# A change to a kernel

A Trainium2 kernel in Tile. Each change is traced through the code before it is run; then its result is given, and at the end why.

## The inputs

From the reference program:

~~~python
D_MODEL = 1024
BATCH = 1
SEQ = 256
DEPTH = 1
GRID_W = 64
CTX_LEN = 256
HEAD_DIM = 64
A_HEADS = 8
A_KV_HEADS = 2
A_GROUP = A_HEADS // A_KV_HEADS
A_WIDTH = A_HEADS * HEAD_DIM
B_HEADS = 4
B_V_DIM = 2 * HEAD_DIM
B_WIDTH = B_HEADS * B_V_DIM
N_BRANCH = 2
A_Q_COLS = A_HEADS * HEAD_DIM
A_KV_COLS = A_KV_HEADS * HEAD_DIM
B_QK_COLS = B_HEADS * 2 * HEAD_DIM
IN_SPLIT = [A_Q_COLS, A_KV_COLS, A_KV_COLS, B_QK_COLS, B_QK_COLS, B_WIDTH, D_MODEL, D_MODEL]
IN_COLS = sum(IN_SPLIT)
IN_OFFSETS = [int(v) for v in np.cumsum(IN_SPLIT)[:-1]]
ROPE_THETA = 10000.0
AXIS_PAIRS = HEAD_DIM // 4
Q_BLOCK = 128
N_EXPERTS = 32
TOP_K = 4
D_EXPERT = D_MODEL
SWIGLU_LIMIT = 7.0
SWIGLU_ALPHA = 1.702
MOE_BLOCK = 128
N_MOD = 6
EPS = 1e-6
SUBLN_EPS = 1e-5
N_HEADS_SB = 8
N_HEADS_FOX = 8
N_HEADS_MOBA = 8
BRANCH_WIDTH = 8 * HEAD_DIM
N_BRANCH_2 = 3
D_FF = 4 * D_MODEL
MOBA_BLOCK = 256
MOBA_TOPK = 3
MOBA_Q_CHUNK = 32
RMS_EPS = 1e-6
NEG_INF = -1e30
FORGET_BIAS_INIT = 2.0
def setup_inputs(seed=0):
    out = dict(first_inputs(seed))
    for name, value in second_inputs(seed + 1).items():
        if name != "x":
            out[name + "_2"] = value
    return out
def setup_inputs(seed=0):
    import zlib
    import numpy as np
    out = dict(_drawn_inputs(seed))
    spreads = {}
    factors = {'norm_attn': 4.557,
     'q_norm_a': 8.0,
     'k_norm_a': 8.0,
     'q_norm_b': 6.902,
     'k_norm_b': 7.443,
     'lambda_q1': 4.374,
     'lambda_q2': 181.104,
     'lambda_k2': 4.676,
     'subln_b': 3.871,
     'router_b': 3.994,
     'b_gate': 8.0,
     'b_up': 8.0,
     'b_down': 8.0,
     'norm_mix_2': 4.473,
     'norm_mlp_2': 9.299,
     'norm_final_2': 19.997}
    for name, (base, spread) in spreads.items():
        noise = np.random.default_rng([zlib.crc32(name.encode()), seed]).standard_normal(out[name].shape)
        drawn = base * np.exp(spread * noise) if base else spread * noise
        out[name] = __import__('jax').numpy.asarray(drawn.astype(out[name].dtype))
    for name, factor in factors.items():
        out[name] = (out[name] * factor).astype(out[name].dtype)
    return out
~~~

## The kernel

This version passes the check below. Parts that the changes do not touch are left out, as marked.

~~~python
from contextlib import ExitStack
import numpy as np
import concourse.bass as bass
import concourse.tile as tile
from concourse import mybir
F32 = mybir.dt.float32
F32R = mybir.dt.float32r
BF = mybir.dt.bfloat16
I32 = mybir.dt.int32
U32 = mybir.dt.uint32
AF = mybir.ActivationFunctionType
OP = mybir.AluOpType
AX = mybir.AxisListType
PSUM = bass.MemoryType.PSUM
D = 1024
T = 256
NE = 32
CAP = 64
NPAIR = NE // 2
SLOTS = 12
EXTRA = 3
def host_constants():
# ... lines 23 to 39 left out
    moe = np.concatenate([iota, eid, base], axis=1)
    after = (p[:, None] > p[None, :]).astype(np.float32)
# ... lines 42 to 51 left out
    return {
        "k_ident": ident,
        "k_rope": np.ascontiguousarray(rope, dtype=np.float32),
        "k_moe": np.ascontiguousarray(moe, dtype=np.float32),
# ... lines 56 to 64 left out
def build(tc, I, out, dbg=None, stop=None):
# ... lines 66 to 68 left out
    def pool(name, bufs=1, st=None, **kw):
        return (st or es).enter_context(tc.tile_pool(name=name, bufs=bufs, **kw))
# ... lines 71 to 74 left out
    def dump(key, ap):
        if dbg and key in dbg:
            nc.sync.dma_start(out=dbg[key], in_=ap)
# ... lines 78 to 81 left out
    small = pool("small", bufs=4)
    whp = pool("whp", bufs=3)
    ring = pool("ring", bufs=SLOTS)
    psp = pool("psp", bufs=8, space=PSUM)
    def bank(which="a", dt=F32, shape=(128, 512)):
        return psp.tile(list(shape), dt, name="bank_" + which, tag="bank")
# ... lines 88 to 93 left out
    def add(key, src, view=None):
        def load(t):
            nc.sync.dma_start(out=t[:, :].rearrange("p (k n) -> p k n", n=src.shape[2]), in_=src)
        specs.append((key, load))
    def add_cols(key, w, c0, ada=(0, 0)):
        src = feat(w, c0, 512)
        for h in range(2):
            add((key, h), src[:, 4 * h:4 * h + 4])
            add_ada(ada[h])
            ada_after[(key, h)] = ada[h]
    def add_rows(key, w, r0):
        src = w[r0:r0 + 512].rearrange("(k p) n -> p k n", p=128)
        for h in range(2):
            add((key, h), src[:, 2 * h:2 * h + 2])
    ada_src = [sl["w_ada"][:, 2048 * g:2048 * g + 2048].rearrange("(k p) n -> p k n", p=128) for g in range(3)]
    ada_todo = [(g, k) for g in (1, 2) for k in range(8)]
    def add_ada(n):
        for _ in range(n):
# ... lines 112 to 114 left out
    def add_oab(key, c0):
# ... lines 116 to 122 left out
        specs.append(((key, 0), load))
        add((key, 1), ob[:, c0:c0 + 512].rearrange("(i p) n -> p i n", p=128))
# ... lines 125 to 152 left out
    for p in range(NPAIR + 1):
        if p < NPAIR:
            add_exp("gate", p, 0)
            add_exp("up", p, 0)
        if p > 0:
            add_exp("down", p - 1, 0)
            add_exp("down", p - 1, 1)
        if p < NPAIR:
            add_exp("gate", p, 1)
            add_exp("up", p, 1)
    for n, c0 in (("a", 0), ("b", 1536), ("c", 3080)):
        add_cols(("k2", n), sl["w_in_2"], c0 + 512)
# ... lines 165 to 182 left out
    def fill():
        while len(live) < room[0] and nxt[0] < len(specs):
            key, load = specs[nxt[0]]
            nxt[0] += 1
            src = ring
            if extra and len(in_extra) < EXTRA and key[0] in ("gate", "up", "down"):
                src = extra[0]
                in_extra.add(key)
            live[key] = src.tile([128, 2048], F32, name="w", tag="w")
            load(live[key])
    def free(key):
        live.pop(key)
        in_extra.discard(key)
# ... lines 196 to 199 left out
    def big(name):
        return ring.tile([128, 2048], F32, name=name, tag="w")
    def big3(name, a):
        return big(name).rearrange("p (a b) -> p a b", a=a)
    dense_keys = ["qa", "kva", "kb", "qb", "vb"] + [("g1", c) for c in range(4)] + [("oab", 0), ("oab", 1), ("wo", 0), ("wo", 1)]
    n1 = 4 * len(dense_keys)
    for n in "abc":
        dense_keys += [("k2", n), ("q2", n), ("v2", n)]
# ... lines 208 to 215 left out
    quarters = []
    half_order = [("qa", 0), ("kva", 0), ("qa", 1), ("kva", 1)]
    for key, hq in half_order + [(key, h) for key in dense_keys[2:] for h in range(2)]:
        for q in (2 * hq, 2 * hq + 1):
            if key == "kva":
                quarters.append(((key, 0), q * 512, 512, q == 3))
            else:
                quarters.append(((key, q // 2), (q % 2) * 1024, 1024, q % 2 == 1))
    split = {}
    nsplit = [0]
    limit = [n1]
    def ensure_split(upto):
        while nsplit[0] < min(upto, limit[0]):
            i = nsplit[0]
            key, o, n, last = quarters[i]
            if key not in live:
                break
            t = live[key]
            wh = whp.tile([128, 1024], F32, name="wh", tag="wh")
            S.activation(r32(wh[:, :n]), t[:, o:o + n], AF.Copy)
            wl = whp.tile([128, 1024], F32, name="wl", tag="wl")
            V.tensor_tensor(r32(wl[:, :n]), t[:, o:o + n], wh[:, :n], op=OP.subtract)
            split[i] = (wh[:, :n], wl[:, :n])
            nsplit[0] += 1
            if last:
                free(key)
    qi = [0]
    bg = []
    def pump(n=1):
        for _ in range(n):
            if bg:
                bg.pop(0)()
    def flush():
        while bg:
            bg.pop(0)()
    def next_quarter(key):
        i = qi[0]
        assert quarters[i][0][0] == key
        ensure_split(i + 3)
        return split.pop(i)
    ada_step = []
    def done_quarter():
        key = quarters[qi[0]][0]
        last = quarters[qi[0]][3]
        qi[0] += 1
        if last:
            for _ in range(ada_after.get(key, 0)):
                ada_step[0]()
    def mm3(o, sh, sl_, mh, ml, first, last):
        PE.matmul(o, r32(sh), r32(mh), start=first, stop=False)
        PE.matmul(o, r32(sh), r32(ml), start=False, stop=False)
        PE.matmul(o, r32(sl_), r32(mh), start=False, stop=last)
    def dense_tok(key, stats, ps, n, steps=1, qs=range(4), packed=False):
        for q in qs:
            wh, wl = next_quarter(key)
            wh = wh.rearrange("p (k n) -> p k n", n=n)
            wl = wl.rearrange("p (k n) -> p k n", n=n)
            kq = wh.shape[1]
            for ti, (hi, lo) in enumerate(stats):
                for k in range(kq):
                    j = q * kq + k
                    mm3(ps[ti], hi(j), lo(j), wh[:, k], wl[:, k], j == 0 and not (packed and ti % 2),
# ... lines 278 to 285 stand in the diff
            for m in range(4):
                for k in range(2):
                    j = 2 * q + k
                    o = ps[m // 2][:, m % 2]
                    c = slice(128 * m, 128 * m + 128)
                    PE.matmul(o, r32(wh[:, k, c]), r32(hi[:, j]), start=j == 0 and m % 2 == 0, stop=False)
                    PE.matmul(o, r32(wh[:, k, c]), r32(lo[:, j]), start=False, stop=False)
                    PE.matmul(o, r32(wl[:, k, c]), r32(hi[:, j]), start=False, stop=j == 7 and m % 2 == 1)
            done_quarter()
            pump(steps)
    def rsqrt(ss, n, scale, eps, out=None):
        dims = [128] + list(n if isinstance(n, tuple) else (n,))
        def tl(nm, dt=F32):
            return small.tile(dims, dt, name=nm, tag=f"{nm}{len(dims)}")
        m, i, y, t = tl("rs_m"), tl("rs_i", I32), tl("rs_y"), tl("rs_t")
        V.tensor_scalar(out=m, in0=ss, scalar1=scale, scalar2=eps, op0=OP.mult, op1=OP.add)
        V.tensor_scalar(out=i, in0=m.bitcast(I32), scalar1=1, scalar2=None, op0=OP.logical_shift_right)
        V.tensor_scalar(out=y.bitcast(I32), in0=i, scalar1=-1.0, scalar2=float(0x5F3759DF), op0=OP.mult, op1=OP.add)
        V.tensor_scalar(out=m, in0=m, scalar1=-0.5, scalar2=None, op0=OP.mult)
        if n == 2:
            o = out if out is not None else y
            for k in range(3):
                for c in range(2):
                    c = slice(c, c + 1)
                    V.scalar_tensor_tensor(out=t[:, c], in0=y[:, c], scalar=y[:, c], in1=m[:, c], op0=OP.mult,
                                           op1=OP.mult)
                for c in range(2):
                    c = slice(c, c + 1)
                    V.scalar_tensor_tensor(out=(o if k == 2 else y)[:, c], in0=t[:, c], scalar=1.5, in1=y[:, c],
                                           op0=OP.add, op1=OP.mult)
            return o
        for _ in range(3):
            V.tensor_tensor(t, y, y, op=OP.mult)
            V.tensor_tensor(t, t, m, op=OP.mult)
            V.scalar_tensor_tensor(out=y, in0=t, scalar=1.5, in1=y, op0=OP.add, op1=OP.mult)
        return y
    x_sb = keep.tile([128, 2, D], F32, name="x_sb")
    ident = keep.tile([128, 128], F32, name="ident")
    ones = keep.tile([128, 128], F32, name="ones")
    cols = keep.tile([128, 96], F32, name="cols")
    mod = keep.tile([128, 3, 4, 4, 2], F32, name="mod")
    gm_b = keep.tile([128, D], F32, name="gm_b")
    kc = keep.tile([128, 256], F32, name="kc")
    iota, eid, ebase = kc[:, 0:64], kc[:, 64:160], kc[:, 160:256]
    kh = keep.tile([128, 512], BF, name="kh")
# ... lines 331 to 335 left out
    def part_sq(parts, tt, h, src):
        junk = whp.tile([128, 1024], F32, name="junk", tag="wh")
        S.activation(junk[:, :src.shape[1]], src, AF.Square, accum_out=parts[:, tt, h:h + 1])
    def new_parts():
        return small.tile([128, 2, 2], F32, name="parts", tag="parts")
    def part_rstd(parts, out=None):
        ss = small.tile([128, 2], F32, name="ss", tag="ss")
        V.tensor_tensor(ss, parts[:, :, 0], parts[:, :, 1], op=OP.add)
# ... lines 344 to 348 left out
    def feat_split(g, gcol, hi, lo):
        ps = bank("a", shape=(128, 2, T))
        transposed(ps, 2 * g, x_sb)
        for j in (2 * g, 2 * g + 1):
            aj = gcol[:, j:j + 1]
            S.activation(r32(hi[:, j]), ps[:, j % 2], AF.Copy, scale=aj)
            V.scalar_tensor_tensor(out=r32(lo[:, j]), in0=ps[:, j % 2], scalar=aj, in1=hi[:, j],
                                   op0=OP.mult, op1=OP.subtract)
    def row_rstd(src):
        ss = small.tile([128, 2], F32, name="ss", tag="ss")
        for tt in range(2):
# ... lines 360 to 362 left out
    def feat_norm(xn, a, b, hi, lo, tmp_pool, groups, eng):
        for g in groups:
            ps = bank("a", shape=(128, 2, T))
            transposed(ps, 2 * g, xn)
            for j in (2 * g, 2 * g + 1):
                tmp = tmp_pool.tile([128, T], F32, name="fn_t", tag="fn_t")
                last = S.activation(r32(hi[:, j]), ps[:, j % 2], AF.Identity, bias=b[:, j:j + 1],
# ... lines 370 to 372 left out
                eng.tensor_tensor(r32(lo[:, j]), tmp, hi[:, j], op=OP.subtract)
# ... lines 374 to 379 left out
    def split_out(hi, lo, src, scale=None):
        if scale is None:
            S.activation(r32(hi), src, AF.Copy)
            V.tensor_tensor(r32(lo), src, hi, op=OP.subtract)
        else:
            S.activation(r32(hi), src, AF.Copy, scale=scale)
            V.scalar_tensor_tensor(out=r32(lo), in0=src, scalar=scale, in1=hi, op0=OP.mult, op1=OP.subtract)
    def body():
        S.preload_act_table_set("exp_and_others")
        ph = phase()
        p1 = pool("p1", st=ph)
        pp = pool("pp", bufs=2, st=ph)
        hi_t = p1.tile([128, 8, T], F32, name="hi_t")
        lo_t = p1.tile([128, 8, T], F32, name="lo_t")
        rwa = p1.tile([128, 8, 32], F32, name="rwa")
        rbr = p1.tile([1, 32], F32, name="rbr")
        xc = big3("xc", 2)
        rows = p1.tile([96, 128], F32, name="rows")
        nc.sync.dma_start(out=x_sb, in_=sl["x"].rearrange("(t p) d -> p t d", p=128))
# ... lines 399 to 414 left out
        ps = bank("b")
        PE.transpose(ps[:, :96], rows, ident[:96, :96])
        V.tensor_copy(cols, ps[:, :96])
# ... lines 418 to 420 left out
        S.activation(sg, cols[:, 0:16], AF.Exp, scale=-1.0)
        V.tensor_scalar(out=sg, in0=sg, scalar1=1.0, scalar2=None, op0=OP.add)
        V.reciprocal(sg, sg)
        for r in range(2):
            V.tensor_tensor(ada_s[:, :, r], cols[:, 8 * r:8 * r + 8], sg[:, 8 * r:8 * r + 8], op=OP.mult)
        xn = big3("xn", 2)
        rx = row_rstd(x_sb)
        for tt in range(2):
            G.tensor_scalar(out=xn[:, tt], in0=x_sb[:, tt], scalar1=rx[:, tt:tt + 1], scalar2=1.0,
# ... lines 430 to 444 left out
        def ada_first(s):
# ... lines 446 to 462 left out
            for f in range(2):
                b0 = 48 + 8 * f + 4 * s
                V.tensor_tensor(mod0[:, f, 4 * s:4 * s + 4].rearrange("p (q i) r -> p q i r", q=2), v[:, f, :, :, 0:2],
                                cols[:, b0:b0 + 4].rearrange("p (q i) -> p q i", q=2).unsqueeze(3)
                                .to_broadcast([128, 2, 2, 2]), op=OP.add)
            js = slice(4 * s, 4 * s + 4)
            for r in range(2):
                V.scalar_tensor_tensor(out=ab[:, 2 * r, js], in0=mod0[:, 1, js, r], scalar=1.0,
                                       in1=cols[:, 16 + 4 * s:20 + 4 * s], op0=OP.add, op1=OP.mult)
                V.tensor_copy(ab[:, 2 * r + 1, js], mod0[:, 0, js, r])
        def ada_one():
# ... lines 474 to 489 left out
            bias = cols[:, 48 + 16 * g:64 + 16 * g].rearrange("p (c i) -> p i c", c=4)
# ... lines 491 to 510 left out
        chi = big3("chi", 8)
        clo = big3("clo", 8)
        set_room(6)
        last = feat_norm(xn, ab[:, 0], ab[:, 1], hi_t, lo_t, small, (0, 1), V)
        with tc.issue_after(last.ins):
            rc = row_rstd(xc)
        for tt in range(2):
            G.tensor_scalar(out=xc[:, tt], in0=xc[:, tt], scalar1=rc[:, tt:tt + 1], scalar2=1.0,
                            op0=OP.mult, op1=OP.mult)
        def stat(hi, lo, tt):
            s = slice(128 * tt, 128 * tt + 128)
            return (lambda j: hi[:, j, s], lambda j: lo[:, j, s])
        tiles4 = [stat(hi_t, lo_t, 0), stat(hi_t, lo_t, 1), stat(chi, clo, 0), stat(chi, clo, 1)]
        tiles2 = tiles4[:2]
        kva = big("kva")
        va = kva[:, 0:512].rearrange("p (k n) -> p k n", k=4)
        ka_t = kva[:, 512:1024]
        vb = big3("vb", 4)
        kb_t = big3("kb_t", 4)
        qq = big("qq").rearrange("p (w i t) -> p w i t", w=2, i=4)
# ... lines 531 to 537 left out
        def rope_apply(src, nh, k, tt, dst, vw=None, pd=None):
# ... lines 539 to 623 left out
        ya = big("ya").rearrange("p (w i t) -> p w i t", w=2, i=4)
# ... lines 625 to 678 left out
        def attend_b():
            units = [(h, qt) for h in range(4) for qt in range(2)]
            st = {}
            def score(u, m):
# ... lines 683 to 687 left out
                if m == 0:
                    st[u] = (pr, rl)
                else:
                    p0, r0 = st[u]
                    G.tensor_scalar(out=pr, in0=pr, scalar1=rl, scalar2=nlam, op0=OP.mult, op1=OP.mult)
                    V.scalar_tensor_tensor(out=p0, in0=p0, scalar=r0, in1=pr, op0=OP.mult, op1=OP.add)
                    st[u] = p0
            def trans(u):
                h, qt = units[u]
                pr = st.pop(u)
# ... lines 698 to 702 left out
                st[u] = at_
            def pv(u):
                h, qt = units[u]
                at_ = st.pop(u)
# ... lines 707 to 722 left out
            def fin1():
                yb_sb = late["sb"]
                late["yb"] = big("yb").rearrange("p (w i t) -> p w i t", w=2, i=4)
# ... lines 726 to 744 left out
        psq = [bank("a") for _ in range(2)]
        dense_tok("qa", tiles2, psq, 512, qs=(0, 1))
        feat_norm(xc, ab[:, 2], ab[:, 3], chi, clo, small, (0, 1), G)
        pk = [bank("a") for _ in range(2)]
        ps = [pk[ti // 2][:, 256 * (ti % 2):256 * (ti % 2) + 256] for ti in range(4)]
        dense_tok("kva", tiles4, ps, 256, qs=(0, 1), packed=True)
        ada_first(1)
        feat_norm(xn, ab[:, 0], ab[:, 1], hi_t, lo_t, small, (2, 3), V)
        dense_tok("qa", tiles2, psq, 512, qs=(2, 3))
# ... lines 754 to 757 left out
        bg.extend(f[2:])
        dense_tok("kva", tiles4, ps, 256, qs=(2, 3), packed=True)
        flush()
        for tt in range(4):
# ... lines 762 to 765 left out
        bg.extend(f[4:])
        ps = [bank("a") for _ in range(4)]
# ... lines 768 to 772 left out
        bg.extend(f[4:])
        ps = [bank("a") for _ in range(2)]
# ... lines 775 to 779 left out
        bg.extend(f[2:])
        ps = [bank("a") for _ in range(4)]
        dense_tok("vb", tiles4, ps, 512)
        flush()
        for tt in range(4):
# ... lines 785 to 811 left out
        for nm in ("b_gate", "b_up"):
            o = b3[nm]
            t = big("bt")
# ... lines 815 to 824 left out
        tg = [big3(f"tg{k}", 8) for k in range(2)]
        bg.extend(attend_a())
        bg.extend(attend_b())
        for c in range(4):
            ps = [bank("a", shape=(128, 2, T)) for _ in range(2)]
            dense_feat(("g1", c), hi_t, lo_t, ps, steps=3)
# ... lines 831 to 842 left out
        for h in range(2):
            pso = [bank("a", shape=(128, 2, T)) for _ in range(2)]
            psq = [bank("b", shape=(128, 2, T)) for _ in range(2)]
            key = ("oab", h)
            for q in range(4):
                wh, wl = next_quarter(key)
# ... lines 849 to 861 left out
            for b in range(2):
                j = 4 * h + 2 * b
                m1 = pp.tile([128, 2, T], F32, name="m1", tag="pexp")
                m2 = pp.tile([128, 2, T], F32, name="m2", tag="pexp1")
                V.scalar_tensor_tensor(out=m1, in0=tg[0][:, j:j + 2], scalar=1.0, in1=pso[b], op0=OP.add, op1=OP.mult)
                V.scalar_tensor_tensor(out=m2, in0=tg[1][:, j:j + 2], scalar=1.0, in1=psq[b], op0=OP.add, op1=OP.mult)
                V.tensor_tensor(m1, m1, m2, op=OP.add)
                split_out(hi_t[:, j:j + 2], lo_t[:, j:j + 2], m1, 0.5)
        V.scalar_tensor_tensor(out=v42(abm[:, 0]), in0=mod_vec(4, 0), scalar=1.0, in1=v42(cols[:, 24:32]),
                               op0=OP.add, op1=OP.mult)
        V.tensor_copy(v42(abm[:, 1]), mod_vec(3, 0))
        V.tensor_tensor(rwa, rw, abm[:, 0].unsqueeze(2).to_broadcast([128, 8, 32]), op=OP.mult)
        shb = whp.tile([128, 8, 128], F32, name="shb", tag="wl")
        V.tensor_copy(shb, abm[:, 1].unsqueeze(2).to_broadcast([128, 8, 128]))
        ps = bank("b", shape=(128, 32))
        PE.matmul(ps, ones[0:1, :], rbr, start=True, stop=False)
        for j in range(8):
            PE.matmul(ps, shb[:, j], rw[:, j], start=False, stop=j == 7)
        V.tensor_copy(rbb, ps)
        parts = new_parts()
        pl = bank("b", shape=(128, 2, 32))
        def router(h):
            xt = whp.tile([128, 4, T], F32, name="xt", tag="wh")
            def t(b):
                def run():
                    ps = bank("b", shape=(128, 2, T))
                    transposed(ps, 4 * h + 2 * b, x_sb)
                    (V.tensor_copy if b else S.copy)(xt[:, 2 * b:2 * b + 2], ps)
                return run
            def m():
                for k in range(4):
                    j = 4 * h + k
                    for tt in range(2):
                        PE.matmul(pl[:, tt], xt[:, k, 128 * tt:128 * tt + 128], rwa[:, j],
                                  start=j == 0 and tt == 0, stop=j == 7 and tt == 1)
            return [t(0), t(1), m]
        for h in range(2):
            ps = [bank("a") for _ in range(2)]
            dense_tok(("wo", h), tiles2, ps, 512)
            for tt in range(2):
                s = slice(512 * h, 512 * h + 512)
                m1 = pp.tile([128, 512], F32, name="m1", tag="pexp")
                V.tensor_tensor(m1, ps[tt], ga_b[:, s], op=OP.mult)
                V.tensor_tensor(x_sb[:, tt, s], x_sb[:, tt, s], m1, op=OP.add)
                part_sq(parts, tt, h, x_sb[:, tt, s])
            bg.extend(router(h))
        flush()
        dump("x1", x_sb)
# ... lines 910 to 919 stand in the diff
        m2 = pool("m2", bufs=2, st=ph)
        extra.append(pool("more", bufs=EXTRA, st=ph))
        set_room(SLOTS + EXTRA)
        rr = m1.tile([128, 2], F32, name="rr")
        part_rstd(parts, rr)
        lg = m1.tile([128, 2, 32], F32, name="lg")
        for tt in range(2):
            V.scalar_tensor_tensor(out=lg[:, tt], in0=pl[:, tt], scalar=rr[:, tt:tt + 1], in1=rbb,
                                   op0=OP.mult, op1=OP.add)
        mx = m1.tile([128, 2, 8], F32, name="tmx")
        ix = m1.tile([128, 2, 8], U32, name="tix")
        xf = m1.tile([128, 2, 8], F32, name="txf")
        pr = m1.tile([128, 2, 4], F32, name="tpr")
        sm = m1.tile([128, 2, 2], F32, name="tsm")
        eq = m2.tile([128, 2, 4, 32], F32, name="teq", tag="sc")
        wt = m1.tile([128, 2, 32], F32, name="wt")
        for tt in range(2):
            V.max(out=mx[:, tt], in_=lg[:, tt])
        V.tensor_tensor(pr, mx[:, :, 0:4], mx[:, :, 0:1].to_broadcast([128, 2, 4]), op=OP.subtract)
        S.activation(pr, pr, AF.Exp)
        for tt in range(2):
            V.max_index(out=ix[:, tt], in_max=mx[:, tt], in_values=lg[:, tt])
        V.tensor_copy(xf, ix)
        V.tensor_tensor(eq, iota[:, :32].unsqueeze(1).unsqueeze(1).to_broadcast([128, 2, 4, 32]),
                        xf[:, :, 0:4].unsqueeze(3).to_broadcast([128, 2, 4, 32]), op=OP.is_equal)
        sel_b = m1.tile([128, 2, 32], BF, name="sel_b")
        with nc.allow_low_precision(reason="at most one of the four is 1, the others are 0"):
            V.tensor_reduce(out=sel_b, in_=eq.rearrange("p t k e -> p t e k"), axis=AX.X, op=OP.add)
        pp_ = bank("b", shape=(128, 2, 32))
        PE.matmul(pp_[:, 0], strict_b, sel_b[:, 0], start=True, stop=True)
        PE.matmul(pp_[:, 1], ones_b, sel_b[:, 0], start=True, stop=False)
        PE.matmul(pp_[:, 1], strict_b, sel_b[:, 1], start=False, stop=True)
        pos = m1.tile([128, 2, 32], F32, name="pos")
        V.scalar_tensor_tensor(out=pos, in0=pp_, scalar=1.0, in1=sel_b, op0=OP.add, op1=OP.mult)
        V.tensor_scalar(out=pos, in0=pos, scalar1=-1.0, scalar2=None, op0=OP.add)
        def token_weights():
            V.tensor_reduce(out=sm[:, :, 0], in_=pr, axis=AX.X, op=OP.add)
            V.reciprocal(sm[:, :, 1], sm[:, :, 0])
            V.tensor_tensor(pr, pr, sm[:, :, 1:2].to_broadcast([128, 2, 4]), op=OP.mult)
            V.tensor_tensor(eq, eq, pr.unsqueeze(3).to_broadcast([128, 2, 4, 32]), op=OP.mult)
            V.tensor_reduce(out=wt, in_=eq.rearrange("p t k e -> p t e k"), axis=AX.X, op=OP.add)
            dump("wt", wt)
            t = m1.tile([128, 2, 32], F32, name="w3t")
            V.tensor_copy(w3[:, :, 0], wt)
            V.tensor_tensor(t, wt, w3[:, :, 0], op=OP.subtract)
# ... lines 965 to 978 left out
        def prep2(p):
# ... lines 980 to 982 left out
            for g in range(8 // n):
                ps = bank("a", shape=(128, n, 2 * CAP))
                for k in range(n):
                    j = n * g + k
                    for tt in range(2):
                        PE.matmul(ps[:, k], x_sb[:, tt, 128 * j:128 * j + 128],
# ... lines 989 to 1035 left out
        acc = [[bank("b") for _ in range(2)] for _ in range(2)]
# ... lines 1037 to 1048 left out
        for tt in range(2):
# ... lines 1050 to 1053 left out
        def expert_mm(nm, p, h, lhs, bias):
            ps = bank("a")
            if bias is not None:
                PE.matmul(ps, sel3[:, 2 * p:2 * p + 2].rearrange("p e s -> p (e s)"),
                          b3[bias][:, 512 * h:512 * h + 512], start=True, stop=False)
            for jh in range(2):
                w = [live[(nm, p, h, jh, ab)].rearrange("p (j n) -> p j n", j=4) for ab in range(2)]
                for jj in range(4):
                    j = 4 * jh + jj
                    for ab in range(2):
                        PE.matmul(ps[64 * ab:64 * ab + 64], lhs(j, ab), w[ab][:, jj],
                                  start=bias is None and j == 0, stop=j == 7)
                for ab in range(2):
                    free((nm, p, h, jh, ab))
            return ps
        def xg_of(p):
            xg = pairs[p]["xg"]
            return lambda j, ab: xg[:, j, 64 * ab:64 * ab + 64]
        def gate(p, h):
            ps = expert_mm("gate", p, h, xg_of(p), "b_gate")
            gs = whp.tile([128, 1024], F32, name="gs", tag="wh")
            g_, s_ = gs[:, 0:512], gs[:, 512:1024]
            V.tensor_scalar(out=g_, in0=ps, scalar1=7.0, scalar2=None, op0=OP.min)
            S.activation(s_, g_, AF.Sigmoid, scale=1.702)
            V.tensor_tensor(g_, g_, s_, op=OP.mult)
            state["g", p, h] = g_
        def up(p, h):
            ps = expert_mm("up", p, h, xg_of(p), "b_up")
            u_ = m2.tile([128, 512], F32, name="e2", tag="e2")
            V.tensor_scalar(out=u_, in0=ps, scalar1=7.0, scalar2=-7.0, op0=OP.min, op1=OP.max)
            V.scalar_tensor_tensor(out=u_, in0=u_, scalar=1.0, in1=state.pop(("g", p, h)), op0=OP.add, op1=OP.mult)
            state["a", p, h] = u_
        def trans(p, h):
            a = state.pop(("a", p, h))
            if h == 0:
                state["at", p] = m2.tile([128, 8, 128], F32, name="at", tag="at")
            ps = bank("a", shape=(128, 4, 128))
            for i in range(4):
                PE.transpose(ps[:, i], a[:, 128 * i:128 * i + 128], ident)
            S.copy(state["at", p][:, 4 * h:4 * h + 4], ps)
        def down(p, h):
            at_ = state["at", p]
            ps = expert_mm("down", p, h, lambda j, ab: at_[:, j, 64 * ab:64 * ab + 64], None)
            ws = pairs[p]["ws"]
            y = whp.tile([128, 1024], F32, name="y", tag="wl")
# ... lines 1099 to 1107 stand in the diff
                    PE.matmul(acc[tt][h], st_, r32(yh), start=False, stop=False)
                    PE.matmul(acc[tt][h], st_, r32(yl), start=False, stop=p == NPAIR - 1)
        it = m1.tile([128, 1], F32, name="it")
        G.memset(it, 0.0)
        def overflow():
            nv = nc.values_load(nov[0:1, 0:1], min_val=0, max_val=16)
            with tc.For_i(0, nv, 1):
                oh = m1.tile([128, 96], F32, name="oh")
                eb = m1.tile([128, 8], F32, name="eb")
                V.scalar_tensor_tensor(out=oh, in0=oidx, scalar=it, in1=ov, op0=OP.is_equal, op1=OP.mult)
                jk = m1.tile([128, 96], F32, name="jk")
                V.scalar_tensor_tensor(out=jk, in0=oh, scalar=1.0, in1=eid, op0=OP.mult, op1=OP.mult,
                                       accum_out=eb[:, 0:1])
                V.scalar_tensor_tensor(out=jk, in0=oh, scalar=1.0, in1=ebase, op0=OP.mult, op1=OP.mult,
                                       accum_out=eb[:, 1:2])
                V.tensor_scalar(out=it, in0=it, scalar1=1.0, scalar2=None, op0=OP.add)
                ei = m1.tile([1, 1], I32, name="ei")
                V.tensor_copy(ei, eb[0:1, 0:1])
                ev = nc.sync.value_load(ei[0:1, 0:1], min_val=0, max_val=NE - 1)
                one = m1.tile([128, 32], F32, name="one")
                V.tensor_scalar(out=one, in0=iota[:, :32], scalar1=eb[:, 0:1], scalar2=None, op0=OP.is_equal)
                jk2 = m1.tile([128, 32], F32, name="jk2")
                for tt in range(2):
                    V.scalar_tensor_tensor(out=jk2, in0=one, scalar=1.0, in1=pos[:, tt], op0=OP.mult, op1=OP.mult,
                                           accum_out=eb[:, 2 + tt:3 + tt])
                    V.scalar_tensor_tensor(out=jk2, in0=one, scalar=1.0, in1=wt[:, tt], op0=OP.mult, op1=OP.mult,
                                           accum_out=eb[:, 4 + tt:5 + tt])
                    V.tensor_scalar(out=eb[:, 2 + tt:3 + tt], in0=eb[:, 2 + tt:3 + tt], scalar1=eb[:, 1:2], scalar2=None,
                                    op0=OP.subtract)
                gr = m2.tile([128, 2, CAP], F32, name="gr", tag="gr")
                gw = m2.tile([128, 2, CAP], F32, name="gw", tag="gb")
                for tt in range(2):
                    V.tensor_scalar(out=gr[:, tt], in0=iota, scalar1=eb[:, 2 + tt:3 + tt],
                                    scalar2=rr[:, tt:tt + 1], op0=OP.is_equal, op1=OP.mult)
                    V.tensor_scalar(out=gw[:, tt], in0=iota, scalar1=eb[:, 2 + tt:3 + tt],
                                    scalar2=eb[:, 4 + tt:5 + tt], op0=OP.is_equal, op1=OP.mult)
                ps = bank("a", shape=(128, 8, CAP))
                for j in range(8):
                    for tt in range(2):
                        PE.matmul(ps[:, j], x_sb[:, tt, 128 * j:128 * j + 128], gr[:, tt], start=tt == 0, stop=tt == 1)
                xo = m2.tile([128, 8, CAP], F32, name="xo", tag="xg")
                V.tensor_tensor(xo, ps, abm[:, 0].unsqueeze(2).to_broadcast([128, 8, CAP]), op=OP.mult)
                V.tensor_tensor(xo, xo, abm[:, 1].unsqueeze(2).to_broadcast([128, 8, CAP]), op=OP.add)
                sw = m2.tile([64, T], F32, name="sw", tag="gr")
                ps = bank("a", shape=(64, T))
# ... lines 1153 to 1162 left out
                            j = 2 * q + k
                            PE.matmul(ps, lhs(j), w[:, k], start=j == 0, stop=j == 7)
                    return ps
                def block_bias(nm, h):
                    t = whp.tile([64, 512], F32, name="bb", tag="wl")
                    nc.sync.dma_start(out=t, in_=sl[nm][bass.ds(ev, 1), 512 * h:512 * h + 512].to_broadcast([64, 512]))
                    return t
                ato = m2.tile([128, 8, CAP], F32, name="ato", tag="at")
                for h in range(2):
                    ps = block_mm("gate", lambda j: xo[:, j], h)
                    bt = block_bias("b_gate", h)
                    g_ = m2.tile([64, 512], F32, name="e2", tag="e2")
                    V.tensor_tensor(g_, ps, bt, op=OP.add)
                    V.tensor_scalar(out=g_, in0=g_, scalar1=7.0, scalar2=None, op0=OP.min)
                    s_ = whp.tile([64, 512], F32, name="s_", tag="wl")
                    S.activation(s_, g_, AF.Sigmoid, scale=1.702)
                    V.tensor_tensor(g_, g_, s_, op=OP.mult)
                    ps = block_mm("up", lambda j: xo[:, j], h)
                    bt = block_bias("b_up", h)
                    u_ = whp.tile([64, 512], F32, name="u_", tag="wl")
                    V.tensor_tensor(u_, ps, bt, op=OP.add)
                    V.tensor_scalar(out=u_, in0=u_, scalar1=7.0, scalar2=-7.0, op0=OP.min, op1=OP.max)
                    V.scalar_tensor_tensor(out=u_, in0=u_, scalar=1.0, in1=g_, op0=OP.add, op1=OP.mult)
                    ps = bank("a", shape=(128, 4, CAP))
                    for i in range(4):
                        PE.transpose(ps[:, i], u_[:, 128 * i:128 * i + 128], ident[:64, :64])
                    V.tensor_copy(ato[:, 4 * h:4 * h + 4], ps)
                for h in range(2):
                    s = slice(512 * h, 512 * h + 512)
                    ps = block_mm("down", lambda j: ato[:, j], h)
                    y_ = whp.tile([64, 512], F32, name="y_", tag="wl")
                    V.tensor_copy(y_, ps)
                    for tt in range(2):
                        PE.matmul(acc[tt][h], sw[:, 128 * tt:128 * tt + 128], y_, start=False, stop=False)
        overflow()
        for p in range(NPAIR + 1):
            if p == NPAIR:
                set_room(5)
            if p < NPAIR:
                gate(p, 0)
            if p > 0:
                trans(p - 1, 1)
            if p < NPAIR:
                up(p, 0)
            if p == 0:
# ... lines 1208 to 1214 stand in the diff
                trans(p, 0)
# ... lines 1216 to 1222 stand in the diff
                    prep2(p + 1)
# ... lines 1224 to 1244 stand in the diff
        nc.scalar.dma_start(out=km, in_=I["k_mix"])
        mask_b, rel_b = km[:, 0:384], km[:, 384:768]
        slope_b = km[:, 768:1792].rearrange("p (h n) -> p h n", h=8)
        pick_b = km[:, 1792:2816].rearrange("p (h n) -> p h n", h=8)
        fw = q1.tile([128, 8, 8], F32, name="fw")
        nc.scalar.dma_start(out=fw, in_=feat(sl["w_in_2"], 3072, 8))
        bf_ = q1.tile([8, 1], F32, name="bf_")
# ... lines 1252 to 1263 stand in the diff
        def spread():
            rd = q1.tile([128, 2, 128], F32, name="rd")
            V.tensor_copy(rd, r2.unsqueeze(2).to_broadcast([128, 2, 128]))
            ps = bank("b", shape=(128, T))
            for tt in range(2):
                PE.matmul(ps[:, 128 * tt:128 * tt + 128], rd[:, tt], ident, start=tt == 0, stop=tt == 1)
            S.copy(rbc, ps)
        bg.extend([lambda: None, lambda: None, spread])
        rbc2 = rbc.unsqueeze(1).to_broadcast([128, 2, T])
        dump("h2", hi_t)
        tiles2 = [(lambda j, s=slice(128 * tt, 128 * tt + 128): hi_t[:, j, s],
# ... lines 1275 to 1286 stand in the diff
            dense_feat(("q2", n), hi_t, lo_t, ps)
            for b in range(2):
                V.scalar_tensor_tensor(out=qt[:, 2 * b:2 * b + 2], in0=ps[b], scalar=0.125, in1=rbc2,
                                       op0=OP.mult, op1=OP.mult)
            ps = [bank("a") for _ in range(2)]
            dense_tok(("v2", n), tiles2, ps, 512)
            for tt in range(2):
                S.activation(vt[:, tt], ps[tt], AF.Copy, scale=r2[:, tt:tt + 1])
            kqv[n] = (kt, qt, vt)
        outs = {}
        def out_tiles(n):
            o = big("oh").rearrange("p (w i t) -> p w i t", w=2, i=4)
            outs[n] = (o[:, 0], o[:, 1])
        def pv_pair(n, i, w0, w1):
            kt, qt, vt = kqv[n]
            if i == 0:
                out_tiles(n)
            ps = bank("b", shape=(128, T))
            for e, w in ((0, w0), (1, w1)):
                c = slice(64 * (2 * i + e), 64 * (2 * i + e) + 64)
                PE.matmul(ps[64 * e:64 * e + 64, :], vt[:, 0, c], w[:, 0:256], start=True, stop=False)
            for e, w in ((0, w0), (1, w1)):
                c = slice(64 * (2 * i + e), 64 * (2 * i + e) + 64)
                PE.matmul(ps[64 * e:64 * e + 64, 128:256], vt[:, 1, c], w[:, 256:384], start=False, stop=True)
            split_out(outs[n][0][:, i], outs[n][1][:, i], ps)
        def stick():
            n = "a"
            zs, sps, ws = {}, {}, {}
            kt, qt, vt = kqv[n]
            def s0(h):
                i = h // 2
                z = bank("b", shape=(128, 384))
                r = slice(64 * (h % 2), 64 * (h % 2) + 64)
                PE.matmul(z[:, 0:256], kt[r, i, 0:128], qt[r, i], start=True, stop=False)
                PE.matmul(z[:, 256:384], kt[r, i, 128:256], qt[r, i, 128:256], start=False, stop=True)
                a = q2.tile([128, 384], F32, name="sa", tag="sa")
                sp = q3.tile([128, 384], F32, name="sp", tag="sp")
                S.activation(a, z, AF.Abs)
                with tc.issue_after(pre.ins):
                    S.activation(a, a, AF.Exp, scale=-1.0)
                    last_ln[0] = S.activation(a, a, AF.Ln, bias=1.0)
                V.scalar_tensor_tensor(out=sp, in0=z, scalar=0.0, in1=a, op0=OP.max, op1=OP.add)
                V.scalar_tensor_tensor(out=a, in0=z, scalar=0.0, in1=a, op0=OP.min, op1=OP.subtract)
                d = sp.rearrange("p (a b) -> p a b", b=128)[:, 0:3:2]
                G.affine_select(out=d, in_=d, pattern=[[0, 2], [1, 128]], compare_op=OP.is_gt, fill=0.0, base=0,
                                channel_multiplier=-1)
# ... lines 1333 to 1356 left out
        cb = q1.tile([128, T], BF, name="cb")
        def forget_gate():
# ... lines 1359 to 1361 left out
            f = q1.tile([8, T], F32, name="f_")
            a = q1.tile([8, T], F32, name="fa")
# ... lines 1364 to 1371 left out
            c = q1.tile([8, T], F32, name="fc")
# ... lines 1373 to 1376 left out
            for k in range(3):
                V.tensor_copy(cb[32 * k:32 * k + 8], c)
                if k < 2:
                    t = q1.tile([8, T], BF, name=f"fb{k}")
                    V.tensor_copy(t, c)
                    V.tensor_tensor(c, c, t, op=OP.subtract)
        hsum = big3("hsum", 8)
# ... lines 1384 to 1429 left out
        def gates(n):
            t = big3("tg", 8)
            for h in range(2):
                ps = [bank("a", shape=(128, 2, T)) for _ in range(2)]
                dense_feat(("g2", n, h), hi_t, lo_t, ps)
# ... lines 1435 to 1440 left out
        def lift(n, t):
            hi, lo = outs["abc"[n]]
            dump("o2" + "abc"[n], hi)
            ps = [bank("a", shape=(128, 2, T)) for _ in range(4)]
            for q in range(4):
                wh, wl = next_quarter(("br", n))
                for m in range(8):
                    o = ps[m // 2][:, m % 2]
                    c = slice(128 * m, 128 * m + 128)
                    PE.matmul(o, r32(wh[:, c]), r32(hi[:, q]), start=q == 0 and m % 2 == 0, stop=False)
                    PE.matmul(o, r32(wh[:, c]), r32(lo[:, q]), start=False, stop=False)
                    PE.matmul(o, r32(wl[:, c]), r32(hi[:, q]), start=False, stop=q == 3 and m % 2 == 1)
                done_quarter()
                pump()
            if n == 0:
                mix.append(big3("mixed", 8))
# ... lines 1457 to 1466 left out
        G.tensor_tensor(hsum, hi_t, lo_t, op=OP.add)
        forget_gate()
        bg.extend(stick())
        project("b")
        flush()
        bg.extend(soft("b"))
# ... lines 1473 to 1476 left out
        bg.extend(soft("c"))
# ... lines 1478 to 1483 left out
        mhi, mlo = big3("mhi", 8), big3("mlo", 8)
# ... lines 1485 to 1489 left out
        parts = new_parts()
        for h in range(2):
            ps = [bank("a") for _ in range(2)]
            dense_tok(("wo2", h), stats, ps, 512)
            for tt in range(2):
                s = slice(512 * h, 512 * h + 512)
                V.tensor_tensor(x_sb[:, tt, s], x_sb[:, tt, s], ps[tt], op=OP.add)
                part_sq(parts, tt, h, x_sb[:, tt, s])
            bg.extend([lambda: None] + [lambda g=2 * h + b: feat_split(g, cols[:, 40:48], hi_t, lo_t) for b in range(2)])
        flush()
        dump("x3", x_sb)
        at("x3")
        set_room(8)
        r = part_rstd(parts)
        rq = q1.tile([128, 2], F32, name="rq")
        V.tensor_tensor(rq, r, r, op=OP.mult)
        acc = [[bank("b") for _ in range(2)] for _ in range(2)]
        hid = {}
        def ff_up(c):
            ps = [bank("a", shape=(128, 2, T)) for _ in range(2)]
            dense_feat(("fu", c), hi_t, lo_t, ps)
            hb = big("hh").rearrange("p (w i t) -> p w i t", w=2, i=4)
# ... lines 1512 to 1531 left out
        nf = big("nf")[:, :D]
# ... lines 1533 to 1538 left out
        parts = new_parts()
        for tt in range(2):
            for h in range(2):
                s = slice(512 * h, 512 * h + 512)
                V.scalar_tensor_tensor(out=x_sb[:, tt, s], in0=acc[tt][h], scalar=rq[:, tt:tt + 1], in1=x_sb[:, tt, s],
                                       op0=OP.mult, op1=OP.add)
                part_sq(parts, tt, h, x_sb[:, tt, s])
        r = part_rstd(parts)
        for tt in range(2):
            V.scalar_tensor_tensor(out=x_sb[:, tt], in0=x_sb[:, tt], scalar=r[:, tt:tt + 1], in1=nf,
                                   op0=OP.mult, op1=OP.mult)
            nc.sync.dma_start(out=out[0, 128 * tt:128 * tt + 128, :], in_=x_sb[:, tt])
        ph.close()
    if True:
        with es:
            try:
                body()
            except Stop:
                for st in reversed(phases):
                    st.close()
# ... lines 1559 to 1577 left out
~~~

## The check

Each version is built for the chip and then run in the instruction-level simulator with its race detector on. The run must end, and the outputs must be finite and agree with the reference within bounds. A version can fail by a data race, a semaphore race, a deadlock, NaN or inf, wrong values, a read of memory that it has not written, or a refusal by the build. The simulator fills memory that was never written with NaN and refuses most reads of bytes that still belong to an earlier tile. Tile gives a tile its slot at its first write; tiles of one tag take their slots in the order in which the code first writes them, while other ready work may be reordered; a deadlock over slots is found when the kernel is built.

## Change 1, to the kernel above

~~~diff
--- before.py
+++ after.py
@@ -278,8 +278,8 @@
                         j == 7 and (not packed or ti % 2 == 1))
             done_quarter()
             pump(steps)
-    def dense_feat(key, hi, lo, ps, steps=1):
-        for q in range(4):
+    def dense_feat(key, hi, lo, ps, steps=1, qs=range(4)):
+        for q in qs:
             wh, wl = next_quarter(key)
             wh = wh.rearrange("p (k n) -> p k n", n=512)
             wl = wl.rearrange("p (k n) -> p k n", n=512)
@@ -910,10 +910,10 @@
         at("x1")
         set_room(12)
         ph.close()
-        moe(pl, parts)
+        begun = moe(pl, parts)
         dump("x2", x_sb)
         at("x2")
-        block2()
+        block2(*begun)
     def moe(pl, parts):
         ph = phase()
         m1 = pool("m1", st=ph)
@@ -1099,9 +1099,9 @@
             yh, yl = y[:, 0:512], y[:, 512:1024]
             split_out(yh, yl, ps, ws)
             state["y", p, h] = (yh, yl)
-        def scatter(p):
+        def scatter(p, hs=(0, 1)):
             sc = pairs[p]["sc"]
-            for h in range(2):
+            for h in hs:
                 yh, yl = state.pop(("y", p, h))
                 for tt in range(2):
                     st_ = r32(sc[:, 128 * tt:128 * tt + 128])
@@ -1208,7 +1208,7 @@
                 prep3(0)
             if p == NPAIR - 1:
                 down_bias()
-            if p > 0:
+            if 0 < p < NPAIR:
                 down(p - 1, 0)
                 down(p - 1, 1)
             if p < NPAIR:
@@ -1216,7 +1216,7 @@
                 if p + 1 < NPAIR:
                     prep1(p + 1)
                 gate(p, 1)
-            if p > 0:
+            if 0 < p < NPAIR:
                 scatter(p - 1)
             if p < NPAIR:
                 if p + 1 < NPAIR:
@@ -1224,21 +1224,33 @@
                 up(p, 1)
                 if p + 1 < NPAIR:
                     prep3(p + 1)
+        hi, lo = big3("hi", 8), big3("lo", 8)
+        parts = new_parts()
+        ps_k = None
+        limit[0] = len(quarters)
         for h in range(2):
+            down(NPAIR - 1, h)
+            if h:
+                ps_k = [bank("a", shape=(128, 2, T)) for _ in range(2)]
+                dense_feat(("k2", "a"), hi, lo, ps_k, qs=(0, 1))
+            scatter(NPAIR - 1, (h,))
             for tt in range(2):
                 s = slice(512 * h, 512 * h + 512)
                 t = m2.tile([128, 512], F32, name="e2", tag="e2")
                 V.tensor_tensor(t, acc[tt][h], gm_b[:, s], op=OP.mult)
                 V.tensor_tensor(x_sb[:, tt, s], x_sb[:, tt, s], t, op=OP.add)
+            for g in (2 * h, 2 * h + 1):
+                feat_split(g, cols[:, 32:40], hi, lo)
+            for tt in range(2):
+                part_sq(parts, tt, h, x_sb[:, tt, 512 * h:512 * h + 512])
         ph.close()
-    def block2():
+        return hi, lo, parts, ps_k
+    def block2(hi_t, lo_t, parts, ps_k):
         ph = phase()
+        kvp = pool("kvp", bufs=2, st=ph)
         q1 = pool("q1", st=ph)
         q2 = pool("q2", bufs=2, st=ph)
         q3 = pool("q3", bufs=3, st=ph)
-        limit[0] = len(quarters)
-        hi_t = q1.tile([128, 8, T], F32, name="hi_t")
-        lo_t = q1.tile([128, 8, T], F32, name="lo_t")
         after = q1.tile([128, 128], F32, name="after")
         nc.scalar.dma_start(out=after, in_=I["k_after"])
         km = q1.tile([128, 2816], BF, name="km")
@@ -1252,12 +1264,6 @@
         nc.scalar.dma_start(out=bf_, in_=I["b_forget_2"].rearrange("o e -> e o"))
         pre = tc.keep_in_program_order(S.preload_act_table_set("natural_log_exp_and_others"))
         last_ln = [None]
-        for g in range(4):
-            feat_split(g, cols[:, 32:40], hi_t, lo_t)
-        parts = new_parts()
-        for h in range(2):
-            for tt in range(2):
-                part_sq(parts, tt, h, x_sb[:, tt, 512 * h:512 * h + 512])
         r2 = q1.tile([128, 2], F32, name="r2")
         part_rstd(parts, r2)
         rbc = q1.tile([128, T], F32, name="rbc")
@@ -1275,12 +1281,16 @@
                    lambda j, s=slice(128 * tt, 128 * tt + 128): lo_t[:, j, s]) for tt in range(2)]
         kqv = {}
         def project(n):
-            kv = big("kv")
+            kv = kvp.tile([128, 2048], F32, name="kv", tag="kv")
             kt = kv[:, :1024].rearrange("p (i t) -> p i t", i=4)
             vt = kv[:, 1024:].rearrange("p (a n) -> p a n", a=2)
             qt = q2.tile([128, 4, T], F32, name="qt", tag="qt")
-            ps = [bank("a", shape=(128, 2, T)) for _ in range(2)]
-            dense_feat(("k2", n), hi_t, lo_t, ps)
+            if n == "a":
+                ps = ps_k
+                dense_feat(("k2", n), hi_t, lo_t, ps, qs=(2, 3))
+            else:
+                ps = [bank("a", shape=(128, 2, T)) for _ in range(2)]
+                dense_feat(("k2", n), hi_t, lo_t, ps)
             for b in range(2):
                 V.tensor_tensor(kt[:, 2 * b:2 * b + 2], ps[b], rbc2, op=OP.mult)
             ps = [bank("a", shape=(128, 2, T)) for _ in range(2)]
~~~

### Trace

1. Hunks, in the diff's order.
 - `dense_feat` gains `qs=range(4)`. It touches the quarters taken, the PSUM tiles `ps` and the number of `pump` calls.
 - `moe` returns `begun`, which is passed on as `block2(*begun)`.
 - `scatter` gains `hs`, choosing which `acc[tt][h]` banks are written.
 - The loop guards become `0 < p < NPAIR`, so pair 15's down and scatter leave the loop.
 - The tail of `moe` allocates `hi`, `lo` on `ring` (tag "w") and `parts` on `small`. It raises `limit`, then per h runs down, the first two quarters of ("k2","a") at h=1, scatter, the residual, `feat_split` and `part_sq`.
 - `block2` drops its own `hi_t`, `lo_t`, splits, `parts` and `limit`, and adds pool `kvp` with 2 bufs.
 - `project` takes `kv` from `kvp`; for "a" it continues `ps_k` with `qs=(2, 3)`.

2. Pair 15's order. At p=16 the loop runs `set_room(5)` and `trans(15, 1)` only, so `state["at", 15]` has both halves before the tail. The tail then runs `down(15, 0)`, `scatter(15, (0,))`, the h=0 residual, `down(15, 1)`, the partial k2, `scatter(15, (1,))` and the h=1 residual. Each `state["y", 15, h]` is written by its `down` and popped once. `acc[tt][h]` gets `stop=p == NPAIR - 1` on its own last matmul before V reads it. Pair 14 is scattered at p=15. This closes.

3. Is `hi` ready for the partial projection? A quarter is 1024 wide with n=512, so k runs 0..1 and j = 2q+k. `qs=(0, 1)` needs j=0..3. At h=0, `for g in (2 * h, 2 * h + 1)` gives g=0,1, and `feat_split` writes j=0..3 from `x_sb` columns 0..511, which the h=0 residual has finished. At h=1, g=2,3 write j=4..7, which `qs=(2, 3)` reads later. The gain `cols[:, 32:40]` is the removed line's. All eight j are written under the names passed to `block2`.

4. Accumulation over the gap. `ps_k` has two banks. Bank b holds m=2b and 2b+1, `start` is set at j=0 on the even m only, and `stop` comes at j=7. The Trainium skill's PSUM page says `first_mm` clears bits over a whole bank and the quadrants written; the odd m then overwrites where bits are clear, and later matmuls add. Other work in the gap uses other tiles of tag "bank", and `ps_k` is not released until V reads it in `project`. At h=1 the demand is two `acc` banks still in use, two `ps_k`, one `down` result and up to two `feat_split` banks: seven of eight. The sum holds.

5. Could the `wl` ring lock? Tag "wl" has 3 bufs. At h=1 the order is y(15,1), wl0, wl1, wl2, then wl3. y is needed until `scatter` after the two quarters. With y, wl0 and wl1 in slots, wl2 needs a release, and wl0's is enough. wl0's readers are the quarter-0 matmuls, which need wh0, wl0, `hi`, `lo` and `ps_k`, not wl2. For wl3 the release by quarter 1's matmuls is likewise enough. No cycle. In "wh", wh2 and wh3 stay across the phase end, and `junk` of `part_sq` takes the third slot in turn.

6. Could the "w" ring lock? With room 15, eight down tiles and up to seven block-2 tiles may be live at p=16. After `down(15, 0)` eleven remain. `hi` and `lo` may therefore have to wait for `down(15, 1)` to release slots. Those matmuls read tiles already loaded and `at`, not `hi` or `lo`, and their result takes a bank beside the two of `feat_split`. No cycle is visible. In block 2, `kv` leaves the ring as `hi`, `lo` join. In the feed-forward part `set_room(8)` plus `hi`, `lo` leaves two slots for `hh` and `nf`. Part of the rest of the ring's use is in lines left out.

7. Space. `hi_t` and `lo_t` were 8*256*4 = 8192 bytes each in `q1`; `kvp` is 2 * 2048*4 = 16384 bytes. The net change is zero. kv "c" reuses kv "a"'s slot, and the printed `flush()` after `project("b")` has drained `stick`, the reader of "a".

8. Who writes `rbc` before `project("a")` reads it? `rbc = q1.tile([128, T], F32, name="rbc")` is written only in `spread`, by `S.copy(rbc, ps)`. `spread` is queued by `bg.extend([lambda: None, lambda: None, spread])` and runs only when popped by `pump` or `flush`.
 - Before: `dense_feat(("k2", n), hi_t, lo_t, ps)` with `steps=1` makes four `pump` calls. The first takes a no-op, the second a no-op, the third (after q=2) `spread`; the fourth finds the list empty. After that `V.tensor_tensor(kt[...], ps[b], rbc2, op=OP.mult)` reads a written `rbc`.
 - After: quarters 0 and 1 are taken in `moe`, before `block2` queues anything, so their two pumps cannot reach `spread`. `dense_feat(..., qs=(2, 3))` in `project("a")` pumps twice: no-op after q=2, no-op after q=3. `spread` is still in `bg`.
 - The next instruction emitted is the b=0 `V.tensor_tensor` into `kt`, with `rbc2` as operand.

9. Does anything else pop `spread` first? `done_quarter` calls only `ada_step`. `next_quarter` and `ensure_split` do not touch `bg`. The printed lines between the `bg.extend` and `project` are a broadcast view, a dump and definitions. The call `project("a")` itself stands in lines left out; the printed lines show no flush ahead of it, and the two leading no-ops in the unchanged queue fit a call with nothing popped earlier.

10. Can scheduling repair this? Dependencies come from access history in code order. The multiply into `kt` is traced before `spread`, so `S.copy(rbc, ...)` becomes a later write after that read, not its producer. `rbc` has had no first write, so at the read it holds no written bytes of its own. `spread` would be popped on the first pump of the q2 projection, after both `kt` multiplies; the `qt` multiplies would then be right, but `kt` is not.

11. Remaining places. `r2` is filled by `part_rstd(parts, r2)` from the `parts` handed over, all four entries written by the h=0 and h=1 `part_sq` calls. `limit[0]` is raised before the first k2 split. Both close on those lines.

12. Weighing. The tail of `moe`, the banks and the "wl" slots hold up on the printed lines. The one fault found does not depend on the schedule: two pumps instead of four leave `spread` queued while `kt` is multiplied by `rbc`. The forecast is a read of a tile that nothing has written. If the simulator let it through, NaN would follow in `kt`, but the read is met first. The doubt left is a pop of `bg` in unseen lines.

Verdict before the run: it reads memory that it has not written, or goes out of bounds (chance of passing: 6 in 100).

### Result

The version read memory that it had not written, or went out of bounds.

~~~text
RuntimeError: Attempt to read data for sbuf tensor rbc_7316 (id: 1089) accessed memory that's potentially conflicting with
  - at_7016 (line 1089, 
~~~

## Trying a fix

Step 8 found this fault. `rbc_7316` (id 1089) is its unwritten `rbc`; `at_7016` (its own line 1089, the cut message's last entry) is presumably an earlier tile on those bytes. `spread` must be popped within the two remaining pumps; dropping both no-ops restores its place after q=2.

~~~diff
--- before.py
+++ after.py
@@ -1275,5 +1275,5 @@
                 PE.matmul(ps[:, 128 * tt:128 * tt + 128], rd[:, tt], ident, start=tt == 0, stop=tt == 1)
             S.copy(rbc, ps)
-        bg.extend([lambda: None, lambda: None, spread])
+        bg.extend([spread])
         rbc2 = rbc.unsqueeze(1).to_broadcast([128, 2, T])
         dump("h2", hi_t)
~~~

The first pump of the resumed k2 projection now emits `spread`, so `S.copy(rbc, ps)` precedes both `kt` multiplies. `r2` is traced earlier, and `spread` takes one bank beside the two of `ps_k`, as before the change. No space is added. A ring deadlock would have stopped the build, which was passed. What remains is a value or race fault later in block 2 that the early stop hid, or left-out lines that touch `bg`. Chance of passing: 87 in 100.

The patched version passed the check.

The run confirms that the patched version passes; it was not run on a chip. The patch cures the fault and adds no ordering beyond what the `kt` multiply needs. In `block2`, one quarter of matmuls, not three, now precedes `spread` in code order. Popping on that first pump assumes that the left-out lines add nothing to `bg` ahead of it. By the pump count, dropping one no-op would also put `spread` before the `kt` multiplies.

## Why change 1 failed

The deciding rule is in the code and the check's statement: for most reads, a tile must be written, in code order, before it is read. A function queued in `bg` writes nothing until `pump` or `flush` pops it.

Before the change, the four pumps of ("k2", "a") all came after `spread` was queued, one more than its two leading no-ops and itself needed. The change left only two pumps after it.

The message does not print the reading instruction; the first `kt` multiply is likely. On a chip (not run) the multiply would take leftover bytes, and `kt` would be wrong.

The trace in hindsight. The forecast was right, and for the right cause. Step 8 decided it by recounting pumps. Step 12's remark that NaN would follow if the read were let through is doubtful: the message names `at_7016`, presumably an earlier tile on those bytes, so the multiply would more likely take that tile's leftover values.

Step 9 rested on left-out lines, where `project("a")` is called. The failing run fits its reading that nothing popped `spread` earlier, and so does the pass once the two no-ops were gone. Step 10's claim that scheduling cannot repair the order is borne out as well.

Step 6 leaned on the unprinted body of `set_room`. The patched version's pass shows that no slot deadlock arises in the rings of steps 5 and 6 or among the banks of step 4; it does not check the counts given there. No second fault showed.

To carry over. When part of a loop that pumps a background queue is moved ahead of the point where that queue is filled, recount the pumps left before the first reader of each queued result.
